# A change to a kernel

A Trainium2 kernel in raw Bass. Each change is traced through the code before it is run; then its result is given, and at the end why.

## The inputs

From the reference program:

~~~python
D_MODEL = 1024
BATCH = 1
SEQ = 512
DEPTH = 2
N_A_LAYERS = DEPTH // 2
CONV_WIDTH = 3
PATTERNS = ((128, 1), (512, 4), (2048, 16))
N_GROUPS = len(PATTERNS)
H_G = 8
HEAD_DIM = 64
D_FF = 4 * D_MODEL
EPS = 1e-5
ALIBI_MAX_BIAS = 8.0
NEG_INF = -1e30
kernel_name = 'yoco_shortconv_dilated_attn_trunk'
_drawn_inputs = setup_inputs
def setup_inputs(seed: int = 0) -> dict:
    key = jax.random.key(seed)
    ks = jax.random.split(key, 14)
    n_a = N_A_LAYERS
    n_b = DEPTH - N_A_LAYERS
    qw = N_GROUPS * H_G * HEAD_DIM
    f32 = jnp.float32
    nrm = lambda k, shape: jax.random.normal(k, shape, f32)
    return {
        'x': nrm(ks[0], (BATCH, SEQ, D_MODEL)),
        'norm_mix': 1.0 + 0.05 * nrm(ks[1], (DEPTH, D_MODEL)),
        'norm_mlp': 1.0 + 0.05 * nrm(ks[2], (DEPTH, D_MODEL)),
        'w_a_in': nrm(ks[3], (n_a, D_MODEL, 3 * D_MODEL)) * D_MODEL ** -0.5,
        'conv_w': nrm(ks[4], (n_a, CONV_WIDTH, D_MODEL)) * CONV_WIDTH ** -0.5,
        'w_a_out': nrm(ks[5], (n_a, D_MODEL, D_MODEL)) * D_MODEL ** -0.5,
        'norm_kv': 1.0 + 0.05 * nrm(ks[6], (D_MODEL,)),
        'w_kv': nrm(ks[7], (D_MODEL, 2 * qw)) * D_MODEL ** -0.5,
        'w_q': nrm(ks[8], (n_b, D_MODEL, qw)) * D_MODEL ** -0.5,
        'w_o': nrm(ks[9], (n_b, H_G * HEAD_DIM, D_MODEL)) * (H_G * HEAD_DIM) ** -0.5,
        'w_up': nrm(ks[10], (DEPTH, D_MODEL, D_FF)) * D_MODEL ** -0.5,
        'w_down': nrm(ks[11], (DEPTH, D_FF, D_MODEL)) * (0.5 * D_FF ** -0.5),
        'norm_final': 1.0 + 0.05 * nrm(ks[12], (D_MODEL,)),
    }
def setup_inputs(seed=0):
    import zlib
    import numpy as np
    out = dict(_drawn_inputs(seed))
    spreads = {}
    factors = {'norm_kv': 4.213}
    for name, (base, spread) in spreads.items():
        noise = np.random.default_rng([zlib.crc32(name.encode()), seed]).standard_normal(out[name].shape)
        drawn = base * np.exp(spread * noise) if base else spread * noise
        out[name] = __import__('jax').numpy.asarray(drawn.astype(out[name].dtype))
    for name, factor in factors.items():
        out[name] = (out[name] * factor).astype(out[name].dtype)
    return out
~~~

## The kernel

This version passes the check below. Parts that the changes do not touch are left out, as marked.

~~~python
from contextlib import ExitStack
import concourse.bass as bass
from concourse import mybir
F32 = mybir.dt.float32
F32R = mybir.dt.float32r
ALU = mybir.AluOpType
ACT = mybir.ActivationFunctionType
AX = mybir.AxisListType
P = 128
SEQ = 512
D = 1024
KC = D // P
FF = 4 * D
HALF = FF // 2
ZC = HALF // P
N_GROUPS, H_G, HEAD = 3, 8, 64
PAIRS = H_G // 2
DILATIONS = (1, 4, 16)
STRIDES = (1, 4, 4)
TILES = SEQ // P
EPS = 1e-5
MASKED = 2.0 ** 126
PANEL = KC * P
RING = 4
RING_ATT = 3
CREDIT = RING
PER_PAIR = 3 * N_GROUPS
# ... lines 28 to 30 left out
HALF_PANELS = ZC + 2 * KC
ATT0 = MLP0 + 2 * HALF_PANELS
WO0 = ATT0 + PAIRS * PER_PAIR
MLP1 = WO0 + KC // 2
N_PANELS = MLP1 + 2 * HALF_PANELS
assert IN0 % RING == OUT0 % RING == MLP0 % RING == ATT0 % RING == WO0 % RING == MLP1 % RING == 0
MIX0, GMLP0, GKV, MIX1, GMLP1, GFIN = (n * KC for n in range(6))
TAPS = 6 * KC
SLOPES = TAPS + 3 * KC
EPSC = SLOPES + H_G
N_CONST = EPSC + 1
SC0, SC1, SC2 = 0, 7 * P, 11 * P
SCORES = 15 * P
SC = (SC0, SC1, SC2)
TILE_COLS = (
# ... lines 46 to 49 left out
PIECES = (
# ... lines 51 to 56 left out
LOTS = ((0, 0, 0, 4), (0, 0, 4, 3), (0, 1, 0, 4), (0, 1, 4, 3), (1, 0, 0, 4), (2, 0, 0, 4), (1, 1, 0, 4), (2, 1, 0, 4))
UNITS = ((0, 0, (0, 1)), (0, 1, (2, 3)), (1, 0, (4, 5)), (1, 1, (6, 7)))
O_USES = N_GROUPS + len(UNITS)
AFTER = (
# ... lines 61 to 64 left out
    ((True, "attend", 2), (True, "turn_p", 6), (True, "turn_p", 7), (False, "scores", 1)),
    ((True, "attend", 3),),
    ((False, "scores", 2),),
    ((False, "rows", 1), (False, "turn_v", 0), (False, "back", 0), (False, "back", 1)),
    ((False, "turn_v", 1),),
)
MAXES, JOINT = N_GROUPS * TILES * 2, 2 * TILES * 2
class Steps:
    def __init__(self):
        self.before, self.here, self.turn, self.per = 0, 0, 0, 0
    def add(self):
        self.here += 1
        return 1
    def count(self):
        return self.turn * self.per + (self.before + self.here) if self.per else self.before + self.here
    def enter(self, turn, per):
        self.before, self.here, self.turn, self.per = self.before + self.here, 0, turn, per
    def leave(self, turns):
        assert self.here == self.per, (self.here, self.per)
        self.before, self.here, self.turn, self.per = self.before + turns * self.per, 0, 0, 0
def yoco_trunk(nc, x_t, weights, consts, dist, ident, out_t):
    ctx = ExitStack()
    with ctx:
        base = (nc.sbuf_base + 63) // 64 * 64
        slab = ctx.enter_context(nc.sbuf_tensor("slab", [P, (nc.sbuf_usable_end - base - 128) // 4], F32))
        at = [base]
        end = nc.sbuf_usable_end - 64
        def place(name, shape, dt, offset=None):
            size = 4
            for n in shape:
                size *= n
            where = at[0] if offset is None else offset
            if offset is None:
                at[0] += (size + 31) // 32 * 32
                assert at[0] <= end, (name, at[0] - end)
            t = nc.alloc_sbuf_tensor_at(name, [P, *shape], dtype=dt, offset=where)
            return t, where + (size + 31) // 32 * 32
# ... lines 102 to 110 left out
        w_raw, _ = place("w_raw", [RING, PANEL], F32)
        hi_area = at[0]
        w_hi, _ = place("w_hi", [RING, PANEL], F32R)
        lo_area = at[0]
        w_lo, _ = place("w_lo", [RING, PANEL], F32R)
        rstd, _ = place("rstd", [SEQ], F32)
        rstd2, _ = place("rstd2", [SEQ], F32)
        sq_area = at[0]
        sq_sum, _ = place("sq_sum", [SEQ], F32)
        sq, _ = place("sq", [SEQ], F32)
        tmp, _ = place("tmp", [2, SEQ], F32)
        tmp2, _ = place("tmp2", [SEQ], F32)
        cst, _ = place("cst", [N_CONST], F32)
        ones, _ = place("ones", [P], F32)
        idn, _ = place("idn", [P], F32)
        ms4, _ = place("ms4", [TILES], F32)
        root4, _ = place("root4", [TILES], F32)
# ... lines 128 to 131 left out
        final, _ = place("final", [KC, SEQ], F32, kv_area)
# ... lines 133 to 146 left out
        rows, nxt = place("rows", [SEQ], F32, sq_area)
        rec, _ = place("rec", [SEQ], F32, nxt)
        acc = tmp
        banks = [ctx.enter_context(nc.psum_tensor(f"bank{n}", [P, SEQ], F32)) for n in range(8)]
        STAT = O_BANK = 7
        S_BANK, T_BANK = 3, 5
        def sem(name):
            return ctx.enter_context(nc.semaphore(name))
# ... lines 155 to 157 left out
        ones_ready = sem("ones_ready")
        vones_ready = sem("vones_ready")
        hi_done = sem("hi_done")
        lo_done = sem("lo_done")
        panel_done = sem("panel_done")
        bank_free = sem("bank_free")
# ... lines 164 to 168 left out
        z_ready, o_ready = sem("z_ready"), sem("o_ready")
        r_done = sem("r_done")
        mixed_ready = sem("mixed_ready")
        h_ready = sem("h_ready")
        sq_step = sem("sq_step")
        sq_ready = sem("sq_ready")
# ... lines 175 to 177 left out
        inv_spread = sem("inv_spread")
        x_squares = sem("x_squares")
        last_square = sem("last_square")
        dve_step = sem("dve_step")
        s_done, s_used = sem("s_done"), sem("s_used")
        mx_ready = sem("mx_ready")
        p_ready = sem("p_ready")
        t_done, t_used = sem("t_done"), sem("t_used")
        ob_filled, ob_free = sem("ob_filled"), sem("ob_free")
        ot_ready = sem("ot_ready")
        out_ready, out_done = sem("out_ready"), sem("out_done")
        X_IN, X_MLP0, X_MIX1, X_MLP1 = 0, KC, 2 * KC, 3 * KC
        Z_Y, Z_MLP0, Z_MLP1 = 0, KC, KC + 2 * ZC
        def order(ap, group):
            r = STRIDES[group]
            return ap if r == 1 else ap.rearrange("p (i r) -> p r i", r=r)
        def grouped(ap, group):
            r = STRIDES[group]
            return ap if r == 1 else ap.rearrange("p (r i) -> p r i", r=r)
        def landed(phase, slot):
            fills = min(phase, ATT0) // RING
            if phase > ATT0:
                fills += (PAIRS * PER_PAIR // RING_ATT if slot < RING_ATT else 0) + (phase - WO0) // RING
            return fills
        block = ctx.enter_context(nc.Block())
        @block.sync
        def _(sp):
            def load(p, slot, ring=RING):
                sp.wait_ge(lo_done, p + (1 - ring + CREDIT))
                sp.dma_start(w_raw[:, slot, :], weights[p]).then_inc(raw_ready[slot], 16)
            sp.dma_start(cst[:, :], consts).then_inc(cst_ready, 16)
            load(0, 0)
            for k in range(KC):
                sp.dma_start(h[:, k, :], x_t[k]).then_inc(x_ready[k], 16)
            for p in range(1, RING):
                load(p, p)
            sp.dma_start(idn[:, :], ident).then_inc(idn_ready, 16)
            with sp.Fori(1, ATT0 // RING) as i:
                for c in range(RING):
                    load(i * RING + c, c)
            for q in range(RING_ATT):
                load(ATT0 + q, q, RING_ATT)
            sp.wait_ge(panel_done, ATT0 + CREDIT)
            sp.dma_start(dst[:, :], dist).then_inc(dst_ready, 16)
            with sp.Fori(0, PAIRS) as i:
                for q in range(PER_PAIR):
                    load(i * PER_PAIR + (ATT0 + RING_ATT + q), q % RING_ATT, RING_ATT)
            load(MLP1 - 1, RING - 1)
            with sp.Fori(MLP1 // RING, N_PANELS // RING) as i:
                for c in range(RING):
                    load(i * RING + c, c)
            for k in range(KC):
                sp.wait_ge(out_ready, k + 1)
                sp.dma_start(out_t[k], final[:, k, :]).then_inc(out_done, 16)
            sp.wait_ge(out_done, 16 * KC)
        @block.tensor
        def _(pe):
            pe.sem_inc(panel_done, CREDIT)
            def products(out, slot, col, hi, lo, chunks, first, last, ready=None):
                for n, k in enumerate(chunks):
                    if ready is not None:
                        pe.wait_ge(ready[0], ready[1] + k + 1)
                    w = slice(col + n * P, col + (n + 1) * P)
                    pe.matmul(out, w_hi[:, slot, w], hi[:, k, :], start=first and n == 0, stop=False)
                    pe.matmul(out, w_hi[:, slot, w], lo[:, k, :], start=False, stop=False)
                    mm = pe.matmul(out, w_lo[:, slot, w], hi[:, k, :], start=False,
                                   stop=last and n == len(chunks) - 1)
                return mm
            def panel(p, slot, bank, hi, lo, chunks=range(KC), first=True, last=True, ready=None, ring=RING):
                pe.wait_ge(lo_done, p + (1 + CREDIT))
                if first:
                    pe.wait_ge(bank_free, p + (1 - ring + CREDIT))
                products(banks[bank][:, :], slot, 0, hi, lo, chunks, first, last, ready).then_inc(panel_done, 1)
            def stats(n, last_apart=False):
                pe.wait_ge(sq_ready, n + 1)
                if last_apart:
                    pe.wait_ge(last_square, 2 if n == 2 else 4)
                for t in range(TILES):
                    tile = slice(t * P, (t + 1) * P)
                    mm = pe.matmul(banks[STAT][:, t:t + 1], sq_sum[:, tile], ones[:, 0:1], start=True,
                                   stop=not last_apart)
                    if last_apart:
                        for part in range(2):
                            mm = pe.matmul(banks[STAT][:, t:t + 1], tmp[:, part, tile], ones[:, 0:1], start=False,
                                           stop=part == 1)
                mm.then_inc(ss_done, 1)
            def spread(n):
                pe.wait_ge(inv_ready, n + 1)
                for t in range(TILES):
                    mm = pe.matmul(banks[STAT][:, t * P:(t + 1) * P], root4[:, t:t + 1].broadcast_to([P, P]),
                                   idn[:, :], start=True, stop=True)
                mm.then_inc(inv_spread, 1)
            def mlp(p0, x_count, z_count, norm):
                for half in range(2):
                    up, down = p0 + half * HALF_PANELS, p0 + half * HALF_PANELS + ZC
                    rounds = ZC // RING
                    with pe.Fori(0, rounds - (half == 0)) as i:
                        for c in range(RING):
                            panel(i * RING + (up + c), c, c, xn_hi, xn_lo,
                                  ready=(xn_ready, x_count) if c == 0 else None)
                    if half == 0:
                        stats(norm)
                        for c in range(RING):
                            panel(up + (rounds - 1) * RING + c, c, c, xn_hi, xn_lo)
                        spread(norm)
                    with pe.Fori(0, 2 * KC // 8) as i:
                        for c in range(8):
                            k0 = KC * (c % 2)
                            panel(i * 8 + (down + c), c % RING, c // 2, z_hi, z_lo, chunks=range(k0, k0 + KC),
                                  first=c % 2 == 0, last=c % 2 == 1,
                                  ready=(z_ready, z_count + half * ZC) if c < 2 else None)
            pe.wait_ge(ones_ready, 1)
            for c in range(RING):
                panel(IN0 + c, c, c, xn_hi, xn_lo, ready=(xn_ready, X_IN) if c == 0 else None)
# ... lines 292 to 303 left out
            def scores(i, g):
                pe.wait_ge(bank_free, i * PER_PAIR + (ATT0 + 2 * g + 2 + CREDIT))
                for n, (e, _, tiles) in enumerate(PIECES[g]):
                    n += PIECE0[g]
                    pe.wait_ge(s_used, i * N_PIECES + (n + 1))
                    heads = slice(HEAD * e, HEAD * e + HEAD)
                    bank, col = banks[S_BANK + n % 2], 0
                    for tile, key, nk in tiles:
                        mm = pe.matmul(bank[:, col:col + nk * P], q_t[heads, g, tile * P:(tile + 1) * P],
                                       k_t[heads, g, key * P:(key + nk) * P], start=True, stop=True)
                        col += nk * P
                    mm.then_inc(s_done, 1)
            def turn_maxima(i, k):
                n = ROWS_PIECE[k]
                pe.wait_ge(mx_ready, i * 2 + (k + 1))
                pe.wait_ge(s_used, i * N_PIECES + (n + 1))
                for t in range(TILES):
                    m = (k * TILES + t) * 2
                    mm = pe.transpose(banks[S_BANK + n % 2][0:2, t * P:(t + 1) * P], mx[:, m:m + 2], idn[:, :])
                mm.then_inc(s_done, 1)
            def maxima_back(i, k):
                n = BACK_PIECE[k]
                pe.wait_ge(s_used, i * N_PIECES + (ROWS_PIECE[1] + 3 if k == 0 else n + 1))
                for t in range(TILES):
                    tokens = rows[0:2, t * P:(t + 1) * P] if k == 0 else rows[0:2, t:SEQ:TILES]
                    mm = pe.matmul(banks[S_BANK + n % 2][:, t * 2:t * 2 + 2], tokens, idn[0:2, 0:2],
                                   start=True, stop=True)
                mm.then_inc(s_done, 1)
            def turn_v(i, g):
                pe.wait_ge(bank_free, i * PER_PAIR + (ATT0 + 6 + g + 1 + CREDIT))
                pe.wait_ge(ob_free, i * O_USES + (g + 1))
                for t in range(TILES):
                    mm = pe.transpose(banks[O_BANK][:, t * P:(t + 1) * P], v_t[:, g % 2, t * P:(t + 1) * P],
                                      idn[:, :])
                mm.then_inc(ob_filled, 1)
            def turn_p(i, n):
                g, e, tile, nt = LOTS[n]
                pe.wait_ge(p_ready, i * 2 + (1 if g == 0 else 2))
                pe.wait_ge(t_used, i * 8 + (n + 1))
                for t in range(nt):
                    c = SC[g] + (tile + t) * P
                    mm = pe.transpose(banks[T_BANK + n % 2][:, t * P:(t + 1) * P], sc[:, e, c:c + P], idn[:, :])
                mm.then_inc(t_done, 1)
            def attend(i, unit):
                part, e, lots = UNITS[unit]
                out, vcols = banks[O_BANK], slice(HEAD * e, HEAD * e + P)
                pe.wait_ge(ob_free, i * O_USES + (4 + unit))
                pe.wait_ge(t_used, i * 8 + (lots[-1] + 3))
                if part == 0:
                    for key in range(TILES):
                        n, nq = lots[key // 2], min(2, TILES - key)
                        c = (2 * key - LOTS[n][2]) * P
                        mm = pe.matmul(out[:, key * P:(key + nq) * P], v_sb[:, 0, key, vcols],
                                       p_t[:, n % 4, c:c + nq * P], start=key == 0,
                                       stop=key == TILES - 1, skip_group_check=True)
                else:
                    for t in range(TILES):
                        for n in lots:
                            mm = pe.matmul(out[:, t * P:(t + 1) * P], v_sb[:, LOTS[n][0], t, vcols],
                                           p_t[:, n % 4, t * P:(t + 1) * P], start=n == lots[0],
                                           stop=n == lots[-1])
                mm.then_inc(ob_filled, 1)
            def pair(i, first):
                for q in range(PER_PAIR):
                    hi, lo = (xn_hi, xn_lo) if q in (1, 3, 5) else (xkv_hi, xkv_lo)
                    ready = ((xkv_ready, 0), (xn_ready, X_MIX1))[q] if first and q < 2 else None
                    panel(i * PER_PAIR + (ATT0 + q), q % RING_ATT, q % RING_ATT, hi, lo, ready=ready,
                          ring=RING_ATT)
                    if first and q == 0:
                        stats(2, last_apart=True)
                    if first and q == 1:
                        spread(2)
                    for before, what, n in AFTER[q]:
                        if before and first:
                            continue
                        j = i - 1 if before else i
# ... lines 380 to 393 left out
            with pe.Fori(1, PAIRS) as i:
                pair(i, False)
            last = PAIRS - 1
            def out_part(j, chunks):
                c, first = (j % 2 * PAIRS + chunks[0]) * P, chunks[0] == 0
                return products(banks[j][:, :], j // 2, c, o_hi, o_lo, chunks, first, chunks[-1] == last)
            turn_v(last, 2)
            turn_p(last, 0)
            turn_p(last, 1)
            pe.wait_ge(o_ready, last)
            pe.wait_ge(lo_done, WO0 + 3 + CREDIT)
            out_part(0, range(last))
            turn_p(last, 2)
            turn_p(last, 3)
            attend(last, 0)
            turn_p(last, 4)
            turn_p(last, 5)
            attend(last, 1)
# ... lines 412 to 421 left out
            out_part(5, range(last))
            pe.wait_ge(lo_done, WO0 + 4 + CREDIT)
            out_part(6, range(last))
            pe.wait_ge(o_ready, PAIRS)
            for j in range(KC):
                mm = out_part(j, range(last, PAIRS) if j < KC - 1 else range(PAIRS))
                if j % 2:
                    mm.then_inc(panel_done, 1)
            mlp(MLP1, X_MLP1, Z_MLP1, 3)
            stats(4, last_apart=True)
            spread(4)
        @block.scalar
        def _(act):
            act.sem_inc(t_used, 2)
            def split(p, slot, fills, ring=RING):
                act.wait_ge(raw_ready[slot], fills * 16)
                act.wait_ge(panel_done, p + (1 - ring + CREDIT))
                act.copy(w_hi[:, slot, :], w_raw[:, slot, :]).then_inc(hi_done, 1)
            def ahead(phase, turn, c, rings=1):
                slot = c % RING
                split(turn * (rings * RING) + (phase + c + RING), slot,
                      turn * rings + (landed(phase, slot) + 2 + c // RING))
            def normed(hi, gain, j, done):
                act.activation(hi[:, j, :], h[:, j, :], ACT.Copy, scale=cst[:, bass.ds(j + gain, 1)]).then_inc(done, 1)
            def root(n):
                act.wait_ge(ss_done, n + 1)
                act.activation(root4[:, :], banks[STAT][:, 0:TILES], ACT.Sqrt, scale=1.0 / D,
                               bias=cst[:, EPSC:EPSC + 1]).then_inc(std_done, 1)
            def mlp(p0, z_count, norm, h_count, gains):
                for half in range(2):
                    up, down = p0 + half * HALF_PANELS, p0 + half * HALF_PANELS + ZC
                    relus = half * ZC + (0 if p0 == MLP0 else 2 * ZC)
                    rounds = ZC // RING
                    def up_turn(i):
                        for c in range(RING):
                            p = i * RING + (up + c)
                            act.wait_ge(bank_free, p + (1 - 2 + CREDIT))
                            act.wait_ge(panel_done, p + (1 + CREDIT))
                            act.activation(tmp[:, c % 2, :], banks[c][:, :], ACT.Relu).then_inc(r_done, 1)
                            act.wait_ge(r_done, i * RING + (relus + c + 1))
                            act.activation(z_hi[:, i * RING + c, :], tmp[:, c % 2, :], ACT.Square).then_inc(zhi_done, 1)
                            ahead(up, i, c)
                    with act.Fori(0, rounds - (half == 0)) as i:
                        up_turn(i)
                    if half == 0:
                        root(norm)
                        up_turn(rounds - 1)
                    def down_turn(i, following=True):
                        for c in range(2 * RING):
                            if half == 1 and c % 2 == 1:
                                if gains:
                                    act.wait_ge(h_ready, i * RING + (h_count + c // 2 + 1))
                                    for hi, gain, done in gains:
                                        normed(hi, gain, i * RING + c // 2, done)
                            if following or (c < RING or p0 == MLP0 and c < 2 * RING - 1):
                                ahead(down, i, c, 2)
                    if half == 0:
                        with act.Fori(0, 2) as i:
                            down_turn(i)
                    else:
                        down_turn(0)
                        down_turn(1, following=False)
                        for k in (KC - 2, KC - 1):
                            act.wait_ge(h_ready, h_count + k + 1)
                            act.activation(tmp[:, k - (KC - 2), :], h[:, k, :], ACT.Square).then_inc(last_square, 1)
            act.wait_ge(cst_ready, 16)
            split(0, 0, 1)
            for k in range(KC):
                act.wait_ge(x_ready[k], 16)
                normed(xn_hi, MIX0, k, xhi_done)
            for c in range(1, RING):
                split(c, c, 1)
            root(0)
            with act.Fori(0, KC // RING) as i:
                for c in range(3 * RING):
                    if c % 3 == 2:
                        act.wait_ge(mixed_ready, i * RING + (c // 3 + 1))
                        act.copy(z_hi[:, i * RING + c // 3, :], mixed[:, :]).then_inc(zhi_done, 1)
                    ahead(IN0, i, c, 3)
            with act.Fori(0, KC // RING) as i:
                for c in range(RING):
                    act.wait_ge(bank_free, i * RING + (OUT0 + c + 1 + CREDIT))
                    normed(xn_hi, GMLP0, i * RING + c, xhi_done)
                    ahead(OUT0, i, c)
            mlp(MLP0, Z_MLP0, 1, 0, ((xn_hi, MIX1, xhi_done), (xkv_hi, GKV, kvhi_done)))
            def exps(i, k):
                act.wait_ge(s_used, i * N_PIECES + (BACK_PIECE[k] + 3))
                for e in range(2):
                    for t in range(TILES):
                        if k == 0:
                            s = sc[:, e, slice(*TILE_COLS[0][t])]
                        else:
                            s = sc[:, e, SC1:].rearrange("p (g t k) -> p t g k", g=2, t=TILES)[:, t, :, :]
                        m = (k * TILES + t) * 2 + e
                        ins = act.activation(s, s, ACT.Exp, bias=negm[:, m:m + 1])
                ins.then_inc(p_ready, 1)
            def copy_lot(i, n):
                nt = LOTS[n][3]
                act.wait_ge(t_done, i * 8 + (n + 1))
                act.wait_ge(ob_filled, i * O_USES + (3 if n < 4 else 4 + (n - 4) // 2))
                act.copy(p_t[:, n % 4, 0:nt * P], banks[T_BANK + n % 2][:, 0:nt * P]).then_inc(t_used, 1)
            def o_hi_part(i):
                act.wait_ge(ot_ready, i + 1)
                act.copy(o_hi[:, i, :], o_t[:, :]).then_inc(ohi_done, 1)
            def pair(i, first):
                for q in range(PER_PAIR):
# ... lines 528 to 549 left out
                copy_lot(last, n)
            o_hi_part(last)
            for c in range(RING):
                for s in range(2):
                    act.wait_ge(h_ready, KC + 2 * c + s + 1)
                    normed(xn_hi, GMLP1, 2 * c + s, xhi_done)
                ahead(WO0, 0, c)
            mlp(MLP1, Z_MLP1, 3, 2 * KC, ())
            root(4)
        @block.vector
        def _(dve):
            dve.sem_inc(lo_done, CREDIT)
            dve.sem_inc(bank_free, CREDIT)
            dve.sem_inc(s_used, 2)
            dve.sem_inc(ob_free, 1)
            steps = Steps()
            def lo_part(lo, x, hi, done):
                dve.tensor_tensor(lo, x, hi.bitcast(F32), ALU.subtract).then_inc(done, 1)
            def split(p, slot):
                dve.wait_ge(hi_done, p + 1)
                lo_part(w_lo[:, slot, :], w_raw[:, slot, :], w_hi[:, slot, :], lo_done)
            def ahead(phase, turn, c, rings=1):
                split(turn * (rings * RING) + (phase + c + RING), c % RING)
            def normed(hi, lo, gain, j, counted, count, done):
                dve.wait_ge(counted, count)
                dve.scalar_tensor_tensor(out=lo[:, j, :], in0=h[:, j, :], scalar=cst[:, bass.ds(j + gain, 1)],
                                         in1=hi[:, j, :].bitcast(F32), op0=ALU.mult,
                                         op1=ALU.subtract).then_inc(done, 1)
            def inverse_rms(n):
                def step(ins):
                    ins.then_inc(dve_step, steps.add())
                    dve.wait_ge(dve_step, steps.count())
                dve.wait_ge(std_done, n + 1)
                dve.tensor_scalar(ms4[:, :], banks[STAT][:, 0:TILES], 1.0 / D, EPS, ALU.mult,
                                  ALU.add).then_inc(dve_step, steps.add())
                step(dve.reciprocal(root4[:, :], root4[:, :]))
                step(dve.tensor_tensor(ms4[:, :], ms4[:, :], root4[:, :], ALU.mult))
                step(dve.tensor_tensor(ms4[:, :], ms4[:, :], root4[:, :], ALU.mult))
                step(dve.tensor_scalar(ms4[:, :], ms4[:, :], -0.5, 1.5, ALU.mult, ALU.add))
                dve.tensor_tensor(root4[:, :], root4[:, :], ms4[:, :], ALU.mult).then_inc(inv_ready, 1)
            def take_rstd(n):
                dve.wait_ge(inv_spread, n + 1)
                dve.tensor_copy(rstd[:, :], banks[STAT][:, :]).then_inc(dve_step, steps.add())
                dve.wait_ge(dve_step, steps.count())
                dve.tensor_tensor(rstd2[:, :], rstd[:, :], rstd[:, :], ALU.mult).then_inc(dve_step, steps.add())
                dve.wait_ge(dve_step, steps.count())
            def mlp(p0, z_count, norm, gains):
                for half in range(2):
                    up, down = p0 + half * HALF_PANELS, p0 + half * HALF_PANELS + ZC
                    relus = half * ZC + (0 if p0 == MLP0 else 2 * ZC)
                    rounds = ZC // RING
                    def up_panel(i, c):
                        dve.wait_ge(z_ready, i * RING + (z_count + half * ZC + c))
                        dve.wait_ge(r_done, i * RING + (relus + c + 1))
                        dve.tensor_tensor(tmp2[:, :], tmp[:, c % 2, :], tmp[:, c % 2, :],
                                          ALU.mult).then_inc(bank_free, 1)
                        dve.wait_ge(bank_free, i * RING + (up + c + 1 + CREDIT))
                        dve.wait_ge(zhi_done, i * RING + (z_count + half * ZC + c + 1))
                        lo_part(z_lo[:, i * RING + c, :], tmp2[:, :], z_hi[:, i * RING + c, :], z_ready)
                        ahead(up, i, c)
                    with dve.Fori(0, rounds - (half == 0)) as i:
                        for c in range(RING):
                            up_panel(i, c)
                    if half == 0:
                        for c in range(RING):
                            up_panel(rounds - 1, c)
                            if c == 0:
                                inverse_rms(norm)
                        take_rstd(norm)
                    dve.wait_ge(z_ready, z_count + (half + 1) * ZC)
                    def down_turn(i, following=True):
                        for c in range(2 * RING):
                            if c % 2 == 1:
                                dve.wait_ge(dve_step, steps.count())
                                j, p = i * RING + c // 2, i * 2 * RING + (down + c)
                                dve.wait_ge(panel_done, p + (1 + CREDIT))
                                dve.tensor_tensor(tmp2[:, :], banks[c // 2][:, :], rstd2[:, :],
                                                  ALU.mult).then_inc(bank_free, 2)
                                dve.wait_ge(bank_free, p + (1 + CREDIT))
                                ins = dve.tensor_tensor(h[:, j, :], h[:, j, :], tmp2[:, :], ALU.add)
                                if half == 0:
                                    ins.then_inc(dve_step, steps.add())
                                else:
                                    ins.then_inc(h_ready, 1)
                                    dve.wait_ge(h_ready, j + ((0 if p0 == MLP0 else 2 * KC) + 1))
                                    for hi, lo, gain, counted, count, done in gains:
                                        normed(hi, lo, gain, j, counted, j + (count + 1), done)
                            if following or (c < RING or p0 == MLP0 and c < 2 * RING - 1):
                                ahead(down, i, c, 2)
                    if half == 0:
                        with dve.Fori(0, 2) as i:
                            steps.enter(i, RING)
                            down_turn(i)
                            steps.leave(2)
                        dve.wait_ge(dve_step, steps.count())
                    else:
                        down_turn(0)
                        down_turn(1, following=False)
# ... lines 648 to 710 left out
            def copy_v(i, g):
                dve.wait_ge(ob_filled, i * O_USES + (g + 1))
                v = v_sb[:, g, :, :].rearrange("p t (a c) -> p t a c", c=HEAD)[:, :, 0:3:2, :]
                dve.tensor_copy(v, banks[O_BANK][:, :].rearrange("p (t a c) -> p t a c", t=TILES,
                                                                 a=2)).then_inc(ob_free, 1)
            def combine(i, unit):
                part, e, _ = UNITS[unit]
                dve.wait_ge(ob_filled, i * O_USES + (4 + unit))
                if part == 0:
                    dve.tensor_copy(acc[:, e, :], banks[O_BANK][:, :]).then_inc(ob_free, 1)
                    return
                dve.wait_ge(ob_free, i * O_USES + (3 + unit))
                total = order(acc[:, e, :], 1)
                dve.tensor_tensor(total, total, grouped(banks[O_BANK][:, :], 1), ALU.add).then_inc(ob_free, 1)
                dve.wait_ge(ob_free, i * O_USES + (5 + unit))
                here, there = (slice(0, HEAD), slice(HEAD, P)) if e == 0 else (slice(HEAD, P), slice(0, HEAD))
                dve.tensor_copy(rec[here, :], acc[there, e, :]).then_inc(dve_step, steps.add())
            def invert():
                dve.wait_ge(dve_step, steps.count())
                dve.reciprocal(rec[:, :], rec[:, :]).then_inc(dve_step, steps.add())
            def normalize():
                dve.wait_ge(dve_step, steps.count())
                for e in range(2):
                    half = slice(e * HEAD, (e + 1) * HEAD)
                    ins = dve.tensor_tensor(o_t[half, :], acc[half, e, :], rec[half, :], ALU.mult)
                ins.then_inc(ot_ready, 1)
            def o_lo_part(i):
                dve.wait_ge(ohi_done, i + 1)
                lo_part(o_lo[:, i, :], o_t[:, :], o_hi[:, i, :], o_ready)
            def score_pieces(i, g):
                def maxima(n, e, c0, tiles):
                    dve.wait_ge(s_used, i * N_PIECES + (n + 3))
                    if g == 0 and n % 2 == 0:
                        runs = [(0, 1, 1), (1, 1, 2)]
                    else:
                        runs = [(tiles[0][0], len(tiles), tiles[0][2])]
                    for t, nt, nk in runs:
                        m0 = (g * TILES + t) * 2 + e
                        s = sc[:, e, c0:c0 + nt * nk * P].rearrange("p (t k) -> p t k", t=nt)
                        ins = dve.tensor_reduce(mx[:, m0:m0 + 2 * (nt - 1) + 1:2], s, AX.X, ALU.max)
                        c0 += nt * nk * P
                    return ins
                before = None
                for n, (e, c0, tiles) in enumerate(PIECES[g]):
                    n += PIECE0[g]
                    width = sum(nk for _, _, nk in tiles) * P
                    dve.wait_ge(s_done, i * N_PIECES + (n + 1))
                    bank = banks[S_BANK + n % 2][:, 0:width]
                    out = sc[:, e, c0:c0 + width]
                    if g == 0:
                        far = dst[:, (0 if n % 2 == 0 else P):][:, 0:width]
                    else:
                        far = dst[:, (4 + g) * P:(5 + g) * P].unsqueeze(1).broadcast_to([P, TILES, P])
                        bank, out = (a.rearrange("p (t k) -> p t k", t=TILES) for a in (bank, out))
                    dve.scalar_tensor_tensor(out=out, in0=far, scalar=slope_now[:, e:e + 1], in1=bank,
                                             op0=ALU.mult, op1=ALU.add).then_inc(s_used, 1)
                    if before:
                        maxima(*before)
                    before = (n, e, c0, tiles)
                ins = maxima(*before)
                if g == 0:
                    ins.then_inc(mx_ready, 1)
                else:
                    ins.then_inc(dve_step, steps.add())
                if g == 2:
                    dve.wait_ge(dve_step, steps.count())
                    first, second = (mx[:, n * 2 * TILES:(n + 1) * 2 * TILES] for n in (1, 2))
                    dve.tensor_tensor(first, first, second, ALU.max).then_inc(mx_ready, 1)
            def join_rows(i, k):
                n = ROWS_PIECE[k]
                dve.wait_ge(s_done, i * N_PIECES + (n + 1))
                row = banks[S_BANK + n % 2][0:2, :]
                if k == 0:
                    dve.tensor_copy(rows[0:2, :], row).then_inc(s_used, 1)
                else:
                    dve.wait_ge(s_used, i * N_PIECES + (ROWS_PIECE[0] + 3))
                    joint = order(rows[0:2, :], k)
                    dve.tensor_tensor(joint, joint, grouped(row, k), ALU.max).then_inc(s_used, 1)
            def negate_maxima(i, k):
                n = BACK_PIECE[k]
                dve.wait_ge(s_done, i * N_PIECES + (n + 1))
                m = 2 * TILES
                dve.tensor_scalar(negm[:, k * m:(k + 1) * m], banks[S_BANK + n % 2][:, 0:m], -1.0, None,
                                  ALU.mult).then_inc(s_used, 1)
            def pair(i, first):
                dve.tensor_copy(slope_now[:, :], cst[:, bass.ds(i * 2 + SLOPES, 2)]).then_inc(dve_step, steps.add())
                dve.wait_ge(dve_step, steps.count())
                for q in range(PER_PAIR):
                    p = i * PER_PAIR + (ATT0 + q)
                    dve.wait_ge(panel_done, p + (1 + CREDIT))
                    g = q // 2 if q < 6 else q - 6
                    to = (k_t, q_t)[q % 2][:, g, :] if q < 6 else v_t[:, g % 2, :]
                    bank = order(banks[q % RING_ATT][:, :], g)
                    if q in (1, 3, 5):
                        dve.scalar_tensor_tensor(out=grouped(to, g), in0=bank, scalar=HEAD ** -0.5,
                                                 in1=order(rstd[:, :], g), op0=ALU.mult,
                                                 op1=ALU.mult).then_inc(bank_free, 1)
                    else:
                        dve.tensor_tensor(grouped(to, g), bank, order(rstd[:, :], g), ALU.mult).then_inc(bank_free, 1)
                    for before, what, n in AFTER[q]:
                        if before and first:
                            continue
                        j = i - 1 if before else i
                        if what == "scores":
                            score_pieces(j, n)
                        elif what == "rows":
                            join_rows(j, n)
                        elif what == "back":
                            negate_maxima(j, n)
                        elif what == "turn_v":
                            copy_v(j, n)
                        elif what == "attend":
# ... lines 823 to 844 left out
            invert()
            normalize()
            o_lo_part(last)
            dve.sem_inc(bank_free, KC // 2)
            for j in range(KC + 1):
                if j < KC:
                    dve.wait_ge(panel_done, WO0 + j // 2 + 1 + CREDIT)
                    dve.tensor_tensor(h[:, j, :], h[:, j, :], banks[j][:, :], ALU.add).then_inc(h_ready, 1)
                if j:
                    dve.wait_ge(h_ready, KC + j)
                    normed(xn_hi, xn_lo, GMLP1, j - 1, xhi_done, X_MLP1 + j, xn_ready)
                    if j % 2 == 0:
                        ahead(WO0, 0, j // 2 - 1)
            mlp(MLP1, Z_MLP1, 3, ())
            inverse_rms(4)
            dve.wait_ge(inv_spread, 5)
            for k in range(KC):
                dve.scalar_tensor_tensor(out=final[:, k, :], in0=h[:, k, :], scalar=cst[:, GFIN + k:GFIN + k + 1],
                                         in1=banks[STAT][:, :], op0=ALU.mult, op1=ALU.mult).then_inc(out_ready, 1)
        @block.gpsimd
        def _(pool):
            pool.memset(ones[:, :], 1.0).then_inc(ones_ready, 1)
            pool.memset(cu[:, 0:2], 0.0).then_inc(ones_ready, 1)
            steps = Steps()
            def squares(n, chunk_ready, chunks=KC, done=sq_ready):
                if n:
                    pool.wait_ge(ss_done, n)
                for k in range(chunks):
                    pool.wait_ge(*chunk_ready(k))
                    if steps.count():
                        pool.wait_ge(sq_step, steps.count())
                    to = sq if k else sq_sum
                    pool.tensor_tensor(to[:, :], h[:, k, :], h[:, k, :], ALU.mult).then_inc(sq_step, steps.add())
                    if k:
                        pool.wait_ge(sq_step, steps.count())
                        ins = pool.tensor_tensor(sq_sum[:, :], sq_sum[:, :], sq[:, :], ALU.add)
                        if k < chunks - 1:
                            ins.then_inc(sq_step, steps.add())
                        else:
                            ins.then_inc(done, 1)
            squares(0, lambda k: (x_ready[k], 16), KC // 2, x_squares)
            squares(1, lambda k: (bank_free, OUT0 + k + 1 + CREDIT))
            squares(2, lambda k: (h_ready, k + 1), KC - 2)
            pool.wait_ge(panel_done, ATT0 + CREDIT)
            pool.memset(v_sb[:, :, :, HEAD:2 * HEAD], 1.0).then_inc(vones_ready, 1)
            squares(3, lambda k: (h_ready, KC + k + 1))
            squares(4, lambda k: (h_ready, 2 * KC + k + 1), KC - 2)
def build(nc, arrays):
    ins = {n: nc.dram_tensor(n, a.shape, F32, kind="ExternalInput").ap() for n, a in arrays.items()}
    out_t = nc.dram_tensor("out_t", (KC, P, SEQ), F32, kind="ExternalOutput").ap()
    yoco_trunk(nc, ins["x_t"], ins["weights"], ins["consts"], ins["dist"], ins["ident"], out_t)
def kernel(x, norm_mix, norm_mlp, w_a_in, conv_w, w_a_out, norm_kv, w_kv, w_q, w_o, w_up, w_down, norm_final):
    import numpy as np
    import concourse.bacc as bacc
    from concourse.bass_utils import run_bass_kernel_spmd
    f = np.float32
    x, norm_mix, norm_mlp, w_a_in, conv_w, w_a_out, norm_kv, w_kv, w_q, w_o, w_up, w_down, norm_final = (
        np.asarray(a) for a in (x, norm_mix, norm_mlp, w_a_in, conv_w, w_a_out, norm_kv, w_kv, w_q, w_o,
                                w_up, w_down, norm_final))
    def blocks(w, row, col, rows=D):
        return w[row:row + rows, col:col + P].reshape(rows // P, P, P).transpose(1, 0, 2)
    panels = []
# ... lines 907 to 909 left out
    def mlp(layer):
        for half in range(2):
            for j in range(ZC):
                yield blocks(w_up[layer], 0, half * HALF + j * P)
            for j in range(KC):
                for part in range(2):
                    yield blocks(w_down[layer], half * HALF + part * D, j * P)
# ... lines 917 to 947 left out
~~~

## The check

Each version is built for the chip and then run in the instruction-level simulator with its race detector on. The run must end, and the outputs must be finite and agree with the reference within bounds. A version can fail by a data race, a semaphore race, a deadlock, NaN or inf, wrong values, a read of memory that it has not written, or a refusal by the build. The simulator fills memory that was never written with NaN and refuses most reads of bytes that still belong to an earlier tile. The race detector takes semaphore waits and drains, with what follows from them, as order. Queue order serves between TensorE's matmuls and transposes, except in the row-tile case below; on another engine it does not order a compute instruction's write after an earlier compute instruction's read, whatever the distance. It also counts as data races, when nothing orders them, two engines on one PSUM bank and 32-partition quadrant, reads included; two matmuls from different row tiles of one tiling mode into one bank and quadrant; and two Pool instructions in which different Q7 cores both read or both write the same 16 partitions, the cores being counted from each operand's start partition. A wait on an engine's compute instruction covers its earlier compute instructions. Most reads of SBUF or PSUM bytes last written under another tensor's name are refused, padding included.

## Change 1, to the kernel above

~~~diff
--- before.py
+++ after.py
@@ -68,6 +68,7 @@
     ((False, "rows", 1), (False, "turn_v", 0), (False, "back", 0), (False, "back", 1)),
     ((False, "turn_v", 1),),
 )
+FINAL_DVE, FINAL_POOL = (0, 1, 3, 4, 6, 7), (2, 5)
 MAXES, JOINT = N_GROUPS * TILES * 2, 2 * TILES * 2
 class Steps:
     def __init__(self):
@@ -185,7 +186,11 @@
         t_done, t_used = sem("t_done"), sem("t_used")
         ob_filled, ob_free = sem("ob_filled"), sem("ob_free")
         ot_ready = sem("ot_ready")
-        out_ready, out_done = sem("out_ready"), sem("out_done")
+        out_ready, pool_out_ready = sem("out_ready"), sem("pool_out_ready")
+        out_done = sem("out_done")
+        rstd_copied = sem("rstd_copied")
+        gained = sem("gained")
+        wo_done = sem("wo_done")
         X_IN, X_MLP0, X_MIX1, X_MLP1 = 0, KC, 2 * KC, 3 * KC
         Z_Y, Z_MLP0, Z_MLP1 = 0, KC, KC + 2 * ZC
         def order(ap, group):
@@ -226,9 +231,13 @@
             with sp.Fori(MLP1 // RING, N_PANELS // RING) as i:
                 for c in range(RING):
                     load(i * RING + c, c)
-            for k in range(KC):
-                sp.wait_ge(out_ready, k + 1)
+            for n, k in enumerate(FINAL_DVE):
+                sp.wait_ge(out_ready, n + 1)
                 sp.dma_start(out_t[k], final[:, k, :]).then_inc(out_done, 16)
+                if n % 2 and n // 2 < len(FINAL_POOL):
+                    sp.wait_ge(pool_out_ready, n // 2 + 1)
+                    k = FINAL_POOL[n // 2]
+                    sp.dma_start(out_t[k], final[:, k, :]).then_inc(out_done, 16)
             sp.wait_ge(out_done, 16 * KC)
         @block.tensor
         def _(pe):
@@ -248,18 +257,16 @@
                 if first:
                     pe.wait_ge(bank_free, p + (1 - ring + CREDIT))
                 products(banks[bank][:, :], slot, 0, hi, lo, chunks, first, last, ready).then_inc(panel_done, 1)
-            def stats(n, last_apart=False):
-                pe.wait_ge(sq_ready, n + 1)
-                if last_apart:
-                    pe.wait_ge(last_square, 2 if n == 2 else 4)
-                for t in range(TILES):
-                    tile = slice(t * P, (t + 1) * P)
-                    mm = pe.matmul(banks[STAT][:, t:t + 1], sq_sum[:, tile], ones[:, 0:1], start=True,
-                                   stop=not last_apart)
-                    if last_apart:
-                        for part in range(2):
-                            mm = pe.matmul(banks[STAT][:, t:t + 1], tmp[:, part, tile], ones[:, 0:1], start=False,
-                                           stop=part == 1)
+            def stats(n, apart=0):
+                for part in range(-1, apart):
+                    if part < 0:
+                        pe.wait_ge(sq_ready, n + 1)
+                    else:
+                        pe.wait_ge(last_square, part + 1)
+                    for t in range(TILES):
+                        squares = (sq_sum if part < 0 else tmp[:, part, :])[:, t * P:(t + 1) * P]
+                        mm = pe.matmul(banks[STAT][:, t:t + 1], squares, ones[:, 0:1], start=part < 0 and t == 0,
+                                       stop=part == apart - 1 and t == TILES - 1, skip_group_check=True)
                 mm.then_inc(ss_done, 1)
             def spread(n):
                 pe.wait_ge(inv_ready, n + 1)
@@ -370,7 +377,7 @@
                     panel(i * PER_PAIR + (ATT0 + q), q % RING_ATT, q % RING_ATT, hi, lo, ready=ready,
                           ring=RING_ATT)
                     if first and q == 0:
-                        stats(2, last_apart=True)
+                        stats(2)
                     if first and q == 1:
                         spread(2)
                     for before, what, n in AFTER[q]:
@@ -397,12 +404,13 @@
             def out_part(j, chunks):
                 c, first = (j % 2 * PAIRS + chunks[0]) * P, chunks[0] == 0
                 return products(banks[j][:, :], j // 2, c, o_hi, o_lo, chunks, first, chunks[-1] == last)
+            pe.wait_ge(o_ready, last)
+            pe.wait_ge(lo_done, WO0 + 3 + CREDIT)
+            pe.wait_ge(bank_free, WO0 - 2 + CREDIT)
+            out_part(0, range(last))
             turn_v(last, 2)
             turn_p(last, 0)
             turn_p(last, 1)
-            pe.wait_ge(o_ready, last)
-            pe.wait_ge(lo_done, WO0 + 3 + CREDIT)
-            out_part(0, range(last))
             turn_p(last, 2)
             turn_p(last, 3)
             attend(last, 0)
@@ -425,10 +433,9 @@
             pe.wait_ge(o_ready, PAIRS)
             for j in range(KC):
                 mm = out_part(j, range(last, PAIRS) if j < KC - 1 else range(PAIRS))
-                if j % 2:
-                    mm.then_inc(panel_done, 1)
+                mm.then_inc(panel_done if j % 2 else wo_done, 1)
             mlp(MLP1, X_MLP1, Z_MLP1, 3)
-            stats(4, last_apart=True)
+            stats(4, apart=2)
             spread(4)
         @block.scalar
         def _(act):
@@ -481,9 +488,13 @@
                     else:
                         down_turn(0)
                         down_turn(1, following=False)
-                        for k in (KC - 2, KC - 1):
-                            act.wait_ge(h_ready, h_count + k + 1)
-                            act.activation(tmp[:, k - (KC - 2), :], h[:, k, :], ACT.Square).then_inc(last_square, 1)
+                        if p0 == MLP1:
+                            for k in (KC - 2, KC - 1):
+                                act.wait_ge(h_ready, h_count + k + 1)
+                                act.activation(tmp[:, k - (KC - 2), :], h[:, k, :],
+                                               ACT.Square).then_inc(last_square, 1)
+            act.wait_ge(ones_ready, 1)
+            act.copy(root4[:, 0:1], ones[:, 0:1])
             act.wait_ge(cst_ready, 16)
             split(0, 0, 1)
             for k in range(KC):
@@ -553,9 +564,14 @@
                 for s in range(2):
                     act.wait_ge(h_ready, KC + 2 * c + s + 1)
                     normed(xn_hi, GMLP1, 2 * c + s, xhi_done)
+                if c < 2:
+                    ahead(WO0, 0, c)
+            for c in (2, 3):
                 ahead(WO0, 0, c)
             mlp(MLP1, Z_MLP1, 3, 2 * KC, ())
             root(4)
+            act.wait_ge(inv_spread, 5)
+            act.copy(rstd[:, :], banks[STAT][:, :]).then_inc(rstd_copied, 1)
         @block.vector
         def _(dve):
             dve.sem_inc(lo_done, CREDIT)
@@ -797,6 +813,8 @@
                 dve.wait_ge(dve_step, steps.count())
                 for q in range(PER_PAIR):
                     p = i * PER_PAIR + (ATT0 + q)
+                    if q == 7:
+                        join_rows(i, 1)
                     dve.wait_ge(panel_done, p + (1 + CREDIT))
                     g = q // 2 if q < 6 else q - 6
                     to = (k_t, q_t)[q % 2][:, g, :] if q < 6 else v_t[:, g % 2, :]
@@ -813,7 +831,7 @@
                         j = i - 1 if before else i
                         if what == "scores":
                             score_pieces(j, n)
-                        elif what == "rows":
+                        elif what == "rows" and n == 0:
                             join_rows(j, n)
                         elif what == "back":
                             negate_maxima(j, n)
@@ -848,17 +866,21 @@
             dve.sem_inc(bank_free, KC // 2)
             for j in range(KC + 1):
                 if j < KC:
-                    dve.wait_ge(panel_done, WO0 + j // 2 + 1 + CREDIT)
+                    if j % 2 == 0:
+                        dve.wait_ge(wo_done, j // 2 + 1)
+                    else:
+                        dve.wait_ge(panel_done, WO0 + j // 2 + 1 + CREDIT)
                     dve.tensor_tensor(h[:, j, :], h[:, j, :], banks[j][:, :], ALU.add).then_inc(h_ready, 1)
                 if j:
                     dve.wait_ge(h_ready, KC + j)
                     normed(xn_hi, xn_lo, GMLP1, j - 1, xhi_done, X_MLP1 + j, xn_ready)
-                    if j % 2 == 0:
-                        ahead(WO0, 0, j // 2 - 1)
+            dve.wait_ge(lo_done, MLP1 + 2 + CREDIT)
+            for c in (2, 3):
+                ahead(WO0, 0, c)
             mlp(MLP1, Z_MLP1, 3, ())
             inverse_rms(4)
             dve.wait_ge(inv_spread, 5)
-            for k in range(KC):
+            for k in FINAL_DVE:
                 dve.scalar_tensor_tensor(out=final[:, k, :], in0=h[:, k, :], scalar=cst[:, GFIN + k:GFIN + k + 1],
                                          in1=banks[STAT][:, :], op0=ALU.mult, op1=ALU.mult).then_inc(out_ready, 1)
         @block.gpsimd
@@ -884,11 +906,23 @@
                             ins.then_inc(done, 1)
             squares(0, lambda k: (x_ready[k], 16), KC // 2, x_squares)
             squares(1, lambda k: (bank_free, OUT0 + k + 1 + CREDIT))
-            squares(2, lambda k: (h_ready, k + 1), KC - 2)
+            squares(2, lambda k: (h_ready, k + 1))
             pool.wait_ge(panel_done, ATT0 + CREDIT)
             pool.memset(v_sb[:, :, :, HEAD:2 * HEAD], 1.0).then_inc(vones_ready, 1)
+            for c in range(2):
+                pool.wait_ge(hi_done, MLP1 + c + 1)
+                pool.tensor_tensor(w_lo[:, c, :], w_raw[:, c, :], w_hi[:, c, :].bitcast(F32),
+                                   ALU.subtract).then_inc(lo_done, 1)
             squares(3, lambda k: (h_ready, KC + k + 1))
             squares(4, lambda k: (h_ready, 2 * KC + k + 1), KC - 2)
+            for n, k in enumerate(FINAL_POOL):
+                pool.tensor_scalar(final[:, k, :], h[:, k, :], cst[:, GFIN + k:GFIN + k + 1], None,
+                                   ALU.mult).then_inc(gained, 1)
+            pool.wait_ge(gained, len(FINAL_POOL))
+            pool.wait_ge(rstd_copied, 1)
+            for k in FINAL_POOL:
+                pool.tensor_tensor(final[:, k, :], final[:, k, :], rstd[:, :],
+                                   ALU.mult).then_inc(pool_out_ready, 1)
 def build(nc, arrays):
     ins = {n: nc.dram_tensor(n, a.shape, F32, kind="ExternalInput").ap() for n, a in arrays.items()}
     out_t = nc.dram_tensor("out_t", (KC, P, SEQ), F32, kind="ExternalOutput").ap()
~~~

### Trace

1. The diff, in order.
 - New `FINAL_DVE = (0,1,3,4,6,7)` and `FINAL_POOL = (2,5)`. New semaphores `pool_out_ready`, `rstd_copied`, `gained`, `wo_done`.
 - SP: output DMAs interleave `out_ready` and `pool_out_ready`.
 - PE `stats`: parts outermost, one `start` in bank 7. `stats(2)` no longer reads `tmp`.
 - PE tail: `out_part(0, range(last))` moves before `turn_v(last, 2)`, with a `bank_free` wait. Even `j` increments `wo_done`.
 - ACT: squares into `tmp` only for MLP1. A first copy into `root4`. `ahead(WO0, 0, 2)` moves later. A last copy of `banks[STAT]` into `rstd`.
 - DVE: `join_rows(i, 1)` moves ahead of panel 7. Even `j` waits `wo_done`. DVE splits only c = 2, 3 of MLP1's first round. The final loop runs over `FINAL_DVE`.
 - Pool: `squares(2)` takes all 8 chunks. Pool writes `w_lo` slots 0 and 1 and `final` chunks 2 and 5.

2. SP output. n = 0..5 waits `out_ready` 1..6 for chunks 0,1,3,4,6,7. At n = 1 `pool_out_ready` 1 gives chunk 2, and at n = 3 `pool_out_ready` 2 gives chunk 5. That is eight DMAs, and `out_done` reaches 128 = 16 * KC. Closed.

3. Does `stats` still sum correctly with `start=part < 0 and t == 0`? The Trainium skill (PSUM) says a first matmul clears the written bits of the whole 2 KiB bank on the quadrants written, and a later one overwrites where the bit is clear and adds where it is set. M is 128, so all four quadrants are cleared. t = 1..3 of part -1 find clear columns and overwrite. For n = 4, parts 0 and 1 find columns 0..3 set and add. With `apart=0` the only part is -1, and `stop` falls at t = 3. Values hold.

4. `last_square` is now incremented only in MLP1, to 1 and then 2. `stats(4, apart=2)` waits `part + 1`, so 1 before `tmp[:, 0]` and 2 before `tmp[:, 1]`. `stats(2)` reads only `sq_sum`, and Pool's `squares(2)` now covers `h_ready` 1..8, all produced by DVE at the end of MLP0. The removed wait also ordered bank 7, but `sq_ready` 3 follows `h_ready`, which follows DVE's `take_rstd(1)`. Closed.

5. Is bank 0 free for the moved `out_part(0)`? In the last pair bank 0 holds q = 0, 3, 6. Panel q = 6 is ATT0 + 27 + 6 = WO0 - 3, and its evacuation brings `bank_free` to WO0 - 2 + CREDIT, which is the new wait. The read is covered. A hang would need `o_ready` 3 or `lo_done` WO0 + 3 + CREDIT to depend on `turn_v(last, 2)`. Those producers sit in the left-out parts of `pair`. The printed lines show no such dependence.

6. Can the moved `join_rows(i, 1)` deadlock? DVE at q = 7 waits for PE's transposed maxima, which `AFTER[7]` places after panel 7 on PE. Panel 7 needs `bank_free` for q = 4 and its own weights, both earlier. `turn_maxima(i, 1)` needs `mx_ready` i*2 + 2, from `score_pieces(i, 2)` at q = 6. PE gets there without DVE's q = 7 work. The `s_used` order (scores, rows 1, back 0, back 1) is unchanged. Closed.

7. `wo_done`: PE increments it at j = 0, 2, 4, 6, and DVE waits 1, 2, 3, 4. Odd j waits `panel_done` WO0 + 1..4 + CREDIT. DVE reads bank j while PE writes bank j + 1, so the banks differ. MLP1's first write of bank 0 waits `xn_ready` X_MLP1 + 1, which follows DVE's read of bank 0; banks 1..3 come after all eight `xn_ready`. Closed.

8. Two engines now increment `lo_done`. Can a wait be met by either? Pool waits `hi_done` MLP1 + c + 1. ACT reaches that only after `panel_done` for WO0 + c. PE's wait `lo_done, WO0 + 4 + CREDIT` precedes those panels' completion, so every earlier DVE increment (total MLP1 + CREDIT) is ordered first. Pool brings it to MLP1 + 2 + CREDIT, and DVE waits exactly that before splitting c = 2, 3. The semaphore order holds. The same chain orders Pool's write of `w_lo` slots 0, 1 after PE's reads and its read of `w_raw` after the DMA. SP's refill of slot 0 waits `lo_done` MLP1 + 1 + CREDIT. Pool stands before `squares(3)`, so nothing circular arises. The operands are SBUF at partition 0; the Trainium skill does not say how Pool rounds into F32R.

9. The first ACT copy writes `root4[:, 0:1]` from `ones` after `ones_ready` 1. `root(0)` overwrites `root4` later, after `ss_done` 1. PE's statistics come behind panels that wait on `xn_ready`, itself behind ACT's `xhi_done` increments, so the early copy appears covered, with part of that chain left out.

10. Pool's `final` chunks. `squares(4, ..., KC - 2)` waits `h_ready` up to 2*KC + 6, so `h[:, 2]` and `h[:, 5]` are complete before the gain multiply. `gained` 2 orders the in-place second multiply. These writes come earlier than before, while PE may still run the down panels of chunks 6 and 7. Could `kv_area` hold z? What else lies there is left out. By its name it begins the `xkv` buffers, which are filled during MLP0's second down phase while `z_hi`/`z_lo` are still being read, so z cannot share them. No fault is shown.

11. The last copy: who else touches bank 7 then? ACT runs:
 `act.wait_ge(inv_spread, 5)` / `act.copy(rstd[:, :], banks[STAT][:, :]).then_inc(rstd_copied, 1)`.
 DVE runs:
 `dve.wait_ge(inv_spread, 5)` / `for k in FINAL_DVE:` with `in1=banks[STAT][:, :]`.
 STAT is 7 for both. Both read all 128 partitions, so all four quadrants, and all 512 columns. Both are released by the same increment of `spread(4)`.

12. Does anything order the two? `rstd_copied` is waited on only by Pool, before its second multiply. DVE has no wait between `inv_spread` 5 and its six reads. ACT waits on no `out_ready`, and `copy` is its last instruction. ACT's previous instruction, `root(4)`, precedes `inv_ready` through `std_done`, but that covers only the old read of columns 0..3. So ACT's copy and DVE's chunk 0 (and later chunks) are concurrent accesses to one bank and quadrant. The Trainium skill (PSUM) states that a ScalarE read with a VectorE read on one bank and quadrant raises `PSUM_COLLISION` and can return wrong data, and the check counts reads too. The finding stands.

13. Weighing: steps 2 to 10 leave no printed fault, only left-out lines in steps 5, 9 and 10. Step 12 is unordered on every schedule, because no semaphore joins ACT's copy to DVE's final loop. The forecast is a data race on PSUM bank 7 at the end of the kernel.

Verdict before the run: it fails with a data race (chance of passing: 4 in 100).

### Result

The version failed with a data race.

~~~text
PsumBankConflict: PSUM bank conflict (core 0): Activation READ(bank7) and the earlier DVE READ(bank7) both use PSUM bank 7, partitions 0-31, and nothing orders them: the earlier instruction is DVE instruction #746 and engine Activation is only synchronized with DVE instructions through #740.
Prior Instruction I-6513 : DVE TensorScalarPtr out=[dt.float32@final_74_set+3584:[[4096, 128], [1, 512]]] in=[dt.float32@h_49_set+3584:[[4096, 128], [1, 512]], dt.float32@cst_65_set+47:[[81, 128], [1, 1]], dt.float32@bank7_set:[[512, 128], [1, 512]]] op0=AluOpType.mult reverse0=False op1=AluOpType.mult reverse1=False apply_transpose=False is_tensor_scalar_addr=False is_scalar_tensor_tensor=True is_tensor_tensor_scan=False negate_second_output=False  update:S[out_ready]++1
Current Instruction I-4716 : ACT TensorCopy wait:S[inv_spread]>=5 out=[dt.float32@rstd_59_set:[[512, 128], [1, 512]]] in=[dt.float32@bank7_set:[[512, 128], [1, 512]]]  update:S[rstd_copied]++1
~~~

## Trying a fix

Step 12 found this: Activation's READ of bank7 (I-4716) and DVE's I-6513, #746, chunk 7 at offset 3584, are unordered, DVE being known only through #740. One order is needed; waiting on rstd_copied in DVE keeps Pool's share concurrent, where delaying ACT's copy would not.

~~~diff
--- before.py
+++ after.py
@@ -880,5 +880,5 @@
             mlp(MLP1, Z_MLP1, 3, ())
             inverse_rms(4)
-            dve.wait_ge(inv_spread, 5)
+            dve.wait_ge(rstd_copied, 1)
             for k in FINAL_DVE:
                 dve.scalar_tensor_tensor(out=final[:, k, :], in0=h[:, k, :], scalar=cst[:, GFIN + k:GFIN + k + 1],
~~~

ACT increments rstd_copied on completion of its copy, which itself waited for inv_spread 5, so DVE's six reads follow both the copy and PE's spread. ACT's copy waits for nothing that DVE's loop produces, so no cycle arises, and Pool's wait on the same count is unaffected. The remaining risk is a second fault in the last Pool multiplies or in the left-out placement of kv_area, though the failing run had already reached DVE's last chunk. Chance of passing: 93 in 100.

The patched version passed the check.

The run confirms that the one wait closes the conflict and that nothing behind it fails the check; the patched version was not run on a chip. It cures the fault and gives up only the overlap of DVE's bank reads with ACT's copy. An ACT wait for `out_ready` 6 before the copy is another place. "where delaying ACT's copy would not" holds for Pool's second multiplies; its gain multiplies wait for neither.

## Why change 1 failed

The rule that decides the case is the check's: two engines on one PSUM bank and quadrant need an order, reads included. One release by `inv_spread` 5 orders each reader after PE, and neither reader after the other.

Before the change DVE alone read the bank there. ACT's earlier read, in `root(4)`, was ordered before DVE's work through `std_done`.

By the Trainium skill's PSUM page, such a pair of reads at the same time raises `PSUM_COLLISION` and mostly returns wrong data. On a chip the outputs could be wrong when the reads overlap; neither version was run on one.

The trace in hindsight. Steps 11 and 12 decided it, and the run bears them out. Steps 5, 9 and 10 rested partly on left-out lines, and step 10 also on a guess from the name `kv_area`. The failing run alone does not close those doubts. The patched version keeps the moved `out_part(0)`, the early `root4` copy, the two-engine `lo_done` and the Pool multiplies, and it passed, so under the checker they are sound; that settles nothing about the chip. No second fault showed.

To carry over. When a second engine gets its own copy out of a PSUM bank that another engine still reads in the same 32-partition quadrant, look for an order between the two readers, direct or through other engines: release by one common wait gives none, and two reads at the same time collide as well.
